# A change to a kernel

A Trainium2 kernel in raw Bass. Each change is traced through the code before it is run; then its result is given, and at the end why.

## The inputs

From the reference program:

~~~python
D_MODEL = 1024
BATCH = 1
SEQ = 1024
DEPTH = 1
CHUNK = 64
N_META = 16
D_MIX = D_MODEL
D_A = D_MIX // 2
HEAD_A = 64
H_A = D_A // HEAD_A
LORA_W = 64
LORA_A = 64
LORA_G = 128
DECAY_SCALE = math.exp(-0.5)
GN_EPS_A = 64e-5
D_B = D_MIX - D_A
H_B = 4
HEAD_B = D_B // H_B
ROPE_BASE = 10000.0
GN_EPS_B = 1e-5
P_A = 3 * D_A + LORA_W + LORA_A + LORA_G
P_B = 4 * D_B
P_IN = P_A + P_B
N_GROUPS = 4
EXPERTS_PER_GROUP = 8
N_EXPERTS = N_GROUPS * EXPERTS_PER_GROUP
TOP_K = 2
D_EXPERT = 512
MOE_BLOCK = 128
NORM_EPS = 1e-6
kernel_name = 'hybrid_rwkv7_retention_hmoe'
_drawn_inputs = setup_inputs
def setup_inputs(seed: int = 0) -> dict:
    key = jax.random.key(seed)
    ks = iter(jax.random.split(key, 32))
    f32 = jnp.float32
    nrm = lambda shape, scale: jax.random.normal(next(ks), shape, f32) * scale
    D = D_MODEL
    return {
        'x': nrm((BATCH, SEQ, D), 1.0),
        'meta_tokens': nrm((N_META, D), 1.0),
        'norm_mix': 1.0 + nrm((DEPTH, D), 0.02),
        'w_in': nrm((DEPTH, D, P_IN), D ** -0.5),
        'shift_mu': jax.random.uniform(next(ks), (DEPTH, P_A), f32, 0.1, 0.9),
        'decay_w0': jax.random.uniform(next(ks), (DEPTH, D_A), f32, -3.0, 3.0),
        'decay_up': nrm((DEPTH, LORA_W, D_A), 0.5 * LORA_W ** -0.5),
        'iclr_a0': nrm((DEPTH, D_A), 0.5),
        'iclr_up': nrm((DEPTH, LORA_A, D_A), 0.5 * LORA_A ** -0.5),
        'gate_up': nrm((DEPTH, LORA_G, D_A), LORA_G ** -0.5),
        'k_k': 0.85 + nrm((DEPTH, D_A), 0.05),
        'k_a': 1.0 + nrm((DEPTH, D_A), 0.05),
        'r_k': nrm((DEPTH, D_A), 0.1),
        'ln_w_a': 1.0 + nrm((DEPTH, D_A), 0.02),
        'ln_b_a': nrm((DEPTH, D_A), 0.02),
        'gn_w_b': 1.0 + nrm((DEPTH, D_B), 0.02),
        'w_out': nrm((DEPTH, D_MIX, D), D_MIX ** -0.5),
        'norm_ffn': 1.0 + nrm((DEPTH, D), 0.02),
        'router_group_w': nrm((DEPTH, D, N_GROUPS), D ** -0.5),
        'router_group_b': nrm((DEPTH, N_GROUPS), 0.01),
        'router_expert_w': nrm((DEPTH, D, N_EXPERTS), D ** -0.5),
        'router_expert_b': nrm((DEPTH, N_EXPERTS), 0.01),
        'moe_w_gate': nrm((DEPTH, N_EXPERTS, D, D_EXPERT), D ** -0.5),
        'moe_w_up': nrm((DEPTH, N_EXPERTS, D, D_EXPERT), D ** -0.5),
        'moe_w_down': nrm((DEPTH, N_EXPERTS, D_EXPERT, D), D_EXPERT ** -0.5),
        'norm_final': 1.0 + nrm((D,), 0.02),
    }
def setup_inputs(seed=0):
    import zlib
    import numpy as np
    out = dict(_drawn_inputs(seed))
    spreads = {}
    factors = {'k_k': 12.132,
     'ln_w_a': 11.381,
     'ln_b_a': 12.337,
     'gn_w_b': 9.553,
     'router_group_b': 19.445,
     'router_expert_b': 21.707,
     'norm_final': 7.85,
     'norm_ffn': 3.857}
    for name, (base, spread) in spreads.items():
        noise = np.random.default_rng([zlib.crc32(name.encode()), seed]).standard_normal(out[name].shape)
        drawn = base * np.exp(spread * noise) if base else spread * noise
        out[name] = __import__('jax').numpy.asarray(drawn.astype(out[name].dtype))
    for name, factor in factors.items():
        out[name] = (out[name] * factor).astype(out[name].dtype)
    return out
~~~

## The kernel

This version passes the check below. Parts that the changes do not touch are left out, as marked.

~~~python
from contextlib import ExitStack
import math
import numpy as np
import concourse.bass as bass
from concourse import mybir
F32, F32R, I32 = mybir.dt.float32, mybir.dt.float32r, mybir.dt.int32
ACT = mybir.ActivationFunctionType
ALU = mybir.AluOpType
X = mybir.AxisListType.X
P = 128
D = 1024
KD = D // P
SEQ = 1024
N_META = 16
NT = SEQ // P + 1
NTX = SEQ // P
TOK = N_META + SEQ
ROWS = NT * P
C = 64
# ... lines 20 to 23 left out
N_GROUPS, PER_GROUP, NE = 4, 8, 32
NR = N_GROUPS + NE
DE = 512
KE = DE // P
DECAY = math.exp(-0.5)
EXTRA = (2 * SEQ - 1) // P
NBLK = NE + EXTRA
# ... lines 31 to 129 left out
def layer(nc, d, out):
    with ExitStack() as top:
        sems = {}
        def sem(name):
            if name not in sems:
                sems[name] = nc.alloc_semaphore(name=name)
            return sems[name]
# ... lines 137 to 140 left out
        def tile(stack, name, shape, dt=F32):
            return stack.enter_context(nc.sbuf_tensor(name, shape, dt))
        scr = lambda name, shape, dt=F32: nc.dram_tensor(name, shape, dt, kind="Internal").ap()
# ... lines 144 to 146 left out
        h2_dram = scr("h2_rows", (SEQ, D))
        u2_dram = scr("u2_rows", (SEQ, D))
        y_dram = scr("y_slots", (NBLK * P, D))
        ps = top.enter_context(nc.psum_tensor("ps", [P, 8, 512], F32))
# ... lines 151 to 158 left out
        def two_names(stack, name, shape, dt, other, other_shape, other_dt=F32):
# ... lines 160 to 174 left out
def project(nc, d, env):
    sem, tile, ps, ident, consts, half, cst = (env[k] for k in ("sem", "tile", "ps", "ident", "consts", "half", "cst"))
    two_names, fm_dram, tm_dram, tm_meta_dram, decay = (env[k] for k in ("two_names", "fm_dram", "tm_dram", "tm_meta_dram", "decay"))
    with ExitStack() as s:
# ... lines 179 to 183 left out
        h_in, u, gain = [tm[:, b, :] for b in range(3)], [tm[:, 3 + b, :] for b in range(2)], tm[:, 5, :]
# ... lines 185 to 245 left out
        with nc.Block() as block:
            @block.sync
            def _(sp):
# ... lines 249 to 252 left out
                def load_x(t):
                    if t >= 3:
                        sp.wait_ge(sem("u_ready"), t - 2)
                    sp.dma_start(h_in[t % 3], x[(t - 1) * P:t * P, :]).then_inc(sem(f"h_loaded{t % 3}"), 16)
# ... lines 257 to 271 left out
                sp.dma_start(h_in[0][0:N_META, :], d["meta_tokens"]).then_inc(sem("h_loaded0"), 16)
# ... lines 273 to 288 left out
                for n in range(1, NB):
# ... lines 290 to 331 left out
                    if n in (16, 18, 20, 22):
# ... lines 333 to 335 left out
                        for a, rows in ((0, rope_1[p][0]), (1, rope_2[p][0])):
                            for h in range(2):
                                sp.dma_start(fm_rows(name, 2 * p + h)[a * C:(a + 1) * C, N_META:TOK],
                                             rows[h * C:(h + 1) * C, N_META:TOK]).then_inc(sem(f"rope_stored{p}"), 16)
# ... lines 340 to 368 left out
            def _(act):
# ... lines 370 to 377 left out
                def high(t):
                    w = N_META if t == 0 else P
                    b_ = 3 + 2 * (t % 2)
                    act.wait_ge(sem("u_turned"), t + 1)
                    act.activation(u_hi[:, :, tile_cols(t)].rearrange("p (a k) t -> p a k t", a=2),
                                   ps[:, b_:b_ + 2, 0:4 * w].rearrange("p a (k t) -> p a k t", k=4),
                                   ACT.Copy).then_inc(sem("u_hi_ready"), 1)
                def split(n):
# ... lines 386 to 388 left out
                    act.activation(w_hi[n % 3][:], w_raw[n % 3][:], ACT.Copy).then_inc(sem("w_hi_ready"), 1)
# ... lines 390 to 414 left out
                def after_loras(q):
                    act.wait_ge(sem("tw_ready"), 3 * (q + 1))
                    act.activation(tw[:], tw[:], ACT.Copy, bias=1.0).then_inc(sem("log_w_ready"), 1)
# ... lines 418 to 429 left out
                def exps(q):
# ... lines 431 to 435 left out
                    act.activation(decay[:, q, 0:2 * NTX], e_x[:, :, C], ACT.Copy).then_inc(sem("decay_kept"), 1)
                    act.activation(decay[:, q, 2 * NTX:], e_m[:, N_META:], ACT.Copy).then_inc(sem("decay_kept"), 1)
                def spread_rnorm(q):
# ... lines 439 to 441 left out
                    act.activation(rnx.rearrange("p (t h c) -> p t h c", h=2, c=C),
                                   rn[:, 1:NT, :].unsqueeze(3).to_broadcast([P, NTX, 2, C]), ACT.Copy).then_inc(sem("rnx_ready"), 1)
                def turned(name, dst, stored):
# ... lines 445 to 448 left out
                    act.activation(dst[:, 0:4, :], ps[:, 5 + i % 2, :].rearrange("p (t c) -> p t c", c=P), ACT.Copy
                                   ).then_inc(sem(f"tm_{name[0]}_ready"), 1)
# ... lines 451 to 502 left out
                def plain(n, r_, dst):
                    c0, c1 = RANGES[r_]
                    act.wait_ge(sem("z_ready"), UNIT_NO[n, r_] + 1)
                    act.activation(dst[:, c0:c1], z_of(n, r_), ACT.Copy).then_inc(sem("zr_done"), 1)
# ... lines 507 to 606 left out
            def _(dve):
# ... lines 608 to 625 left out
                def low_rows(t):
# ... lines 627 to 629 left out
                    dve.tensor_tensor(four(u_lo[:, :, tile_cols(t)]), ps[:, b_:b_ + 2, 0:4 * w].rearrange("p a (k t) -> p a k t", k=4),
                                      four(u_hi[:, :, tile_cols(t)].bitcast(F32)), ALU.subtract).then_inc(sem("u_lo_ready"), 1)
                def low(n):
                    dve.wait_ge(sem("w_hi_ready"), n + 1)
                    dve.tensor_tensor(w_lo[n % 3][:], w_raw[n % 3][:], w_hi[n % 3][:].bitcast(F32), ALU.subtract
                                      ).then_inc(sem("w_lo_ready"), 1)
# ... lines 636 to 676 left out
                def turned(name, dst, stored):
# ... lines 678 to 681 left out
                    dve.tensor_copy(dst[:, 4:8, :], ps[:, 5 + i % 2, :].rearrange("p (t c) -> p t c", c=P)
                                    ).then_inc(sem(f"tm_{name[0]}_ready"), 1)
# ... lines 684 to 720 left out
                def removal(q):
                    for f in range(2):
                        i = FILL["rn", q, f]
                        dve.wait_ge(sem("filled"), i + 1)
                        cols = slice(N_META + 512 * f, N_META + 512 * (f + 1))
# ... lines 726 to 788 left out
                def rope(j):
                    p, cols = j % 2, slice(N_META if j < 2 else 0, TOK)
# ... lines 791 to 804 left out
                    for dst, z, table in ((o1, za, cos), (t1, zb, sin), (o2, za, sin), (t2, zb, cos)):
                        dve.tensor_tensor(dst[:, cols], z[:, cols], table[:, cols], ALU.mult).then_inc(sem("rope_products"), 1)
                    dve.wait_ge(sem("rope_products"), 4 * j + 2)
                    dve.tensor_tensor(o1[:, cols], o1[:, cols], t1[:, cols], ALU.subtract).then_inc(sem("rope_ready"), 1)
                    dve.wait_ge(sem("rope_products"), 4 * j + 4)
                    dve.tensor_tensor(o2[:, cols], o2[:, cols], t2[:, cols], ALU.add).then_inc(sem("rope_ready"), 1)
# ... lines 811 to 922 left out
            def _(pe):
                pe.wait_ge(sem("consts_loaded"), 16)
                def turn(t):
# ... lines 926 to 929 left out
                    for k_ in range(KD):
                        last = pe.transpose(ps[:, b_ + k_ // 4, (k_ % 4) * w:(k_ % 4 + 1) * w],
                                            u[t % 2][0:w, k_ * P:(k_ + 1) * P], ident[0:w, 0:w])
                    last.then_inc(sem("u_turned"), 1)
# ... lines 934 to 950 left out
                def lora_ups(q, r_):
# ... lines 952 to 957 left out
                    for half_, bank in ((0, 3), (1, 4)):
                        rows = slice(half_ * C, (half_ + 1) * C)
# ... lines 960 to 977 left out
                def bank_of(fill):
                    i = FILL[fill]
                    if i >= 2:
# ... lines 981 to 987 left out
                        else:
                            pe.wait_ge(sem(f"tm_{kind}_ready"), 2 * rest[0] + 2)
# ... lines 990 to 1099 left out
def mix(nc, d, env):
    sem, tile, ps, ident, cst = (env[k] for k in ("sem", "tile", "ps", "ident", "cst"))
    fm_dram, tm_dram, tm_meta_dram, h2_dram, u2_dram, y_dram, half, logits, decay = (
# ... lines 1103 to 1106 left out
    with ExitStack() as s:
        def sb(name, *shape):
            return tile(s, name, [P, *shape])
# ... lines 1110 to 1114 left out
        h_in, h2, u2, u2_t = sb("h_res", D), sb("h2", D), sb("u2", D), sb("u2_t", KD, P)
        mixed_a, mixed_b = sb("mixed_a", 4, P), [sb(f"mixed_b{b}", 4, P) for b in range(2)]
        ld_t, ld, lo, ak_t, rb_t, rk_t, l2, l2_t, l4, l4_t, inv, x_m, x_t, x2_t, x_p, q_m, rz_t, y = (
# ... lines 1118 to 1158 left out
        with nc.Block() as block:
            @block.sync
            def _(sp):
                def load_fm(t, first, last):
                    cols = slice(N_META + (t - 1) * P, N_META + t * P)
                    a, b = 4 * FM_NAMES.index(first), 4 * FM_NAMES.index(last) + 4
                    sp.dma_start(fm[t % 2][:, a:b, :], fm_dram[:, a:b, cols]).then_inc(sem(f"fm_{first}_loaded{t % 2}"), 16)
# ... lines 1166 to 1169 left out
                def load_h(t):
                    sp.dma_start(h_in[:], d["x"][(t - 1) * P:t * P, :]).then_inc(sem("h_res_loaded"), 16)
                def store_h2(n):
                    sp.wait_ge(sem("h2_ready"), 2 * n)
                    sp.dma_start(h2_dram[(n - 1) * P:n * P, :], h2[:]).then_inc(sem("h2_stored"), 16)
# ... lines 1175 to 1195 left out
                for i in range(EXTRA):
                    sp.dma_start(y_dram[(NE + i) * P:(NE + i + 1) * P, :], zero).then_inc(sem("zero_stored"), 16)
# ... lines 1198 to 1239 left out
            def _(act):
                def copy(dst, src, after, count, done):
                    act.wait_ge(sem(after), count)
                    act.activation(dst, src, ACT.Copy).then_inc(sem(done), 1)
# ... lines 1244 to 1247 left out
                def mean_square(n):
# ... lines 1249 to 1251 left out
                    act.activation(u2[:], h2[:], ACT.Square, scale=D ** -0.5, accum_out=stat[:, 7, 2:3]).then_inc(sem("h2_mean_square"), 1)
# ... lines 1253 to 1266 left out
                def body(t):
# ... lines 1268 to 1308 left out
            def _(dve):
                dve.memset(zero, 0.0).then_inc(sem("zeroed"), 1)
                def tt(dst, a, b, op, done):
                    dve.tensor_tensor(dst, a, b, op).then_inc(sem(done), 1)
# ... lines 1313 to 1364 left out
                def residual(n, c):
                    cols = slice(c * 512, (c + 1) * 512)
# ... lines 1367 to 1384 left out
                def step(ins):
                    route_steps[0] += 1
                    ins.then_inc(sem("route_step"), 1)
                    dve.wait_ge(sem("route_step"), route_steps[0])
# ... lines 1389 to 1422 left out
                def rows(n, bank=6):
# ... lines 1424 to 1484 left out
                def body(t):
# ... lines 1486 to 1614 left out
            def _(pe):
# ... lines 1616 to 1733 left out
                def turn_u2(n):
                    pe.wait_ge(sem("u2_ready"), n)
                    turn4(6, u2[:, 0:512]).then_inc(sem("u2_turned0"), 1)
                    turn4(7, u2[:, 512:D]).then_inc(sem("u2_turned1"), 1)
# ... lines 1738 to 1785 left out
                def body(t):
# ... lines 1787 to 1863 left out
                    chunks(3, [(lo, inv)]).then_inc(sem("x_t_done"), 1)
                    chunks(4, [(inv, lo)]).then_inc(sem("x_m_done"), 1)
# ... lines 1866 to 1944 left out
def dispatch_and_experts(nc, d, out, env):
    sem, tile, ps, ident = (env[k] for k in ("sem", "tile", "ps", "ident"))
    two_names, cst = env["two_names"], env["route_cst"]
    h2_dram, u2_dram, y_dram, half, logits = (env[k] for k in ("h2_dram", "u2_dram", "y_dram", "half", "logits"))
    hot, e_max, r_of, slot_row, count = (env[k] for k in ("hot", "e_max", "r_of", "slot_row", "count"))
    NTR = NT - 1
    with ExitStack() as outer:
        slots = tile(outer, "slots", [P, 2, NTR], I32)
        weight = tile(outer, "weight", [P, 2, NTR])
        extra = tile(outer, "extra", [1, 1 + EXTRA], I32)
        rows_at = -(-nc.sbuf_base // 32) * 32
# ... lines 1956 to 1964 stand in the diff
            def sb(name, *shape):
                return tile(s, name, [P, *shape])
            h_at = -(-nc.sbuf_base // 32) * 32
# ... lines 1968 to 1974 stand in the diff
            x_rows = [sb(f"x_rows{b}", D) for b in range(2)]
            x_hi, x_lo = (tile(s, n, [P, KD, P], F32R) for n in ("x_hi", "x_lo"))
            hid_hi, hid_lo = (tile(s, n, [P, KE, P], F32R) for n in ("hid_hi", "hid_lo"))
            act_t, hid = sb("act_t", DE), sb("hid", DE)
            y_out = [sb(f"y_out{b}", D) for b in range(2)]
            more_row = tile(s, "more_row", [P, 1], I32)
            gain = sb("norm_final_rows", D)
            rms = sb("rms", 3, NTR)
            g_max, g_exp, g_prob, e_gap, e_ratio = sb("g_max", NTR), sb("g_exp", NTR, N_GROUPS), sb("g_prob", NTR), sb("e_gap", NTR), sb("e_ratio", NTR)
# ... lines 1984 to 1989 stand in the diff
            def run_pairs(eng, body, count):
                body(0, 0, 0, True, False)
                body(1, 1, 0, False, False)
                with eng.Fori(1, count // 2 - 1) as i:
                    body(2 * i, 0, i, False, False)
# ... lines 1995 to 2006 stand in the diff
                @block.sync
                def _(sp):
                    for b in range(2):
                        sp.dma_start(gate_raw[b][:], one(wg_v, b)).then_inc(sem(f"w_gate_loaded{b}"), 16)
                        sp.dma_start(up_raw[b][:], one(wu_v, b)).then_inc(sem(f"w_up_loaded{b}"), 16)
                        sp.dma_start(down_raw[b][:], one(wd_v, b)).then_inc(sem(f"w_down_loaded{b}"), 16)
                    sp.dma_start(gain[:], d["norm_final"].partition_broadcast(P)).then_inc(sem("last_gain_loaded"), 16)
                    def gate_up(e, b):
                        sp.wait_ge(sem("gate_done"), e - 1)
                        sp.dma_start(gate_raw[b][:], one(wg_v, e)).then_inc(sem(f"w_gate_loaded{b}"), 16)
                        sp.wait_ge(sem("up_done"), e - 1)
                        sp.dma_start(up_raw[b][:], one(wu_v, e)).then_inc(sem(f"w_up_loaded{b}"), 16)
                    def down(e, b):
                        sp.wait_ge(sem("down_done"), e - 1)
                        sp.dma_start(down_raw[b][:], one(wd_v, e)).then_inc(sem(f"w_down_loaded{b}"), 16)
# ... lines 2022 to 2024 left out
                    with sp.Fori(2, NE // 2) as i:
                        gate_up(2 * i, 0)
                        down(2 * i - 1, 1)
                        gate_up(2 * i + 1, 1)
                        down(2 * i, 0)
                    down(NE - 1, 1)
                    def more(n):
                        sp.wait_ge(sem("down_done"), n + NE - 1)
                        sp.wait_ge(sem("up_done"), n + NE - 1)
                        e = sp.value_load(extra[0:1, bass.ds(n, 1)], min_val=0, max_val=NE - 1)
                        sp.dma_start(gate_raw[0][:], one(wg_v, e)).then_inc(sem("more_w_loaded"), 16)
                        sp.dma_start(up_raw[0][:], one(wu_v, e)).then_inc(sem("more_w_loaded"), 16)
                        sp.dma_start(down_raw[0][:], one(wd_v, e)).then_inc(sem("more_w_loaded"), 16)
# ... lines 2038 to 2048 stand in the diff
                    def bring_x(e):
                        if e >= 2:
                            pool.wait_ge(sem("x_turned"), e - 1)
                        pool.indirect_dma_start(x_rows[e % 2][:], None, u2_dram, bass.IndirectOffsetOnAxis(ap=slot_row[:, e:e + 1], axis=0)
# ... lines 2053 to 2058 stand in the diff
                    bring_x(0)
                    bring_x(1)
                    low("gate", 0)
                    for e in range(NE):
                        if e + 2 < NE:
                            bring_x(e + 2)
                        low("up", e)
                        if e >= 1:
                            low("down", e - 1)
                        if e + 1 < NE:
                            low("gate", e + 1)
                    low("down", NE - 1)
                    def more(n):
                        pool.wait_ge(sem("x_rows_loaded1"), 16 * NE // 2)
# ... lines 2073 to 2088 stand in the diff
                                           ).then_inc(sem("rms_ready"), 1)
                    AHEAD = 5
                    for t in range(AHEAD):
                        bring_y(t)
                    for t in range(NTR):
                        root(t)
                        if t + AHEAD < NTR:
                            bring_y(t + AHEAD)
                @block.scalar
                def _(act):
                    def high(name, e, b):
                        raw, lo, hi, cut = matrices[name]
                        if not is_first(e):
                            act.wait_ge(sem(f"{name}_done"), e)
                        act.activation(hi[:], raw[b][:], ACT.Copy).then_inc(sem(f"{name}_hi_ready"), 1)
                    def turned_x(e):
                        act.wait_ge(sem("x_turned"), e + 1)
                        act.activation(x_hi[:], ps[:, 4:6, :].rearrange("p a (k t) -> p (a k) t", t=P), ACT.Copy
                                       ).then_inc(sem("x_hi_ready"), 1)
                    def gated(e):
                        act.wait_ge(sem("gate_done"), e + 1)
# ... lines 2110 to 2116 stand in the diff
                        if not (isinstance(e, int) and e < 2):
                            act.wait_ge(sem(f"y_stored{b}"), 16 * n)
                        act.activation(y_out[b][:], ps[:, 6:8, :].rearrange("p a c -> p (a c)"), ACT.Copy).then_inc(sem("y_evacuated"), 1)
                        act.wait_ge(sem("y_evacuated"), e + 1)
                        act.dma_start(y_dram[bass.ds(e * P, P), :], y_out[b][:]).then_inc(sem(f"y_stored{b}"), 16)
                    def body(e, b, n, first, last):
                        if not (isinstance(e, int) and e < 2):
                            finish(e - 2, b, n - 1)
                        if not first:
                            act.wait_ge(sem(f"w_down_loaded{1 - b}"), 16 * (n + b))
                            high("down", e - 1, 1 - b)
# ... lines 2128 to 2130 left out
                        if not last:
                            act.wait_ge(sem(f"w_gate_loaded{1 - b}"), 16 * (n + b + 1))
                            high("gate", e + 1, 1 - b)
                            turned_x(e + 1)
                            act.wait_ge(sem(f"w_up_loaded{1 - b}"), 16 * (n + b + 1))
                            high("up", e + 1, 1 - b)
# ... lines 2137 to 2140 left out
                    act.wait_ge(sem("w_gate_loaded0"), 16)
                    high("gate", 0, 0)
                    act.wait_ge(sem("w_up_loaded0"), 16)
# ... lines 2144 to 2154 stand in the diff
                        act.wait_ge(sem("more_w_loaded"), n * 48)
                        for name in ("gate", "up", "down"):
                            high(name, e, 0)
                        turned_x(e)
                        gated(e)
                        turned_hid(e)
                        act.wait_ge(sem("down_done"), n + NE)
                        act.activation(y_out[0][:], ps[:, 6:8, :].rearrange("p a c -> p (a c)"), ACT.Copy).then_inc(sem("y_evacuated"), 1)
                    over_extra(act, more)
                    for t in range(NTR):
                        act.wait_ge(sem("h3_ready"), t + 1)
                        act.activation(y_in[:, 0, t, :], h_in[:, t, :], ACT.Square, scale=D ** -0.5, accum_out=rms[:, 0, t:t + 1]
                                       ).then_inc(sem("last_mean_square"), 1)
                        if t >= 1:
                            act.wait_ge(sem("out_ready"), t)
                            act.dma_start(out[(t - 1) * P:t * P, :], y_in[:, 1, t - 1, :]).then_inc(sem("out_stored"), 16)
                    act.wait_ge(sem("out_ready"), NTR)
                    act.dma_start(out[(NTR - 1) * P:NTR * P, :], y_in[:, 1, NTR - 1, :]).then_inc(sem("out_stored"), 16)
                @block.vector
                def _(dve):
# ... lines 2175 to 2180 stand in the diff
                    def turned_x(e):
                        dve.wait_ge(sem("x_hi_ready"), e + 1)
                        dve.tensor_tensor(x_lo[:], ps[:, 4:6, :].rearrange("p a (k t) -> p (a k) t", t=P), x_hi[:].bitcast(F32),
# ... lines 2184 to 2191 stand in the diff
                            dve.wait_ge(sem("hid_turned"), e)
                        dve.scalar_tensor_tensor(hid[:], act_t[:], 1.0, ps[:, 0, :], ALU.add, ALU.mult).then_inc(sem("hid_half"), 1)
                    def whole_hid(e):
# ... lines 2195 to 2197 left out
                    def body(e, b, n, first, last):
                        low("up", e, b)
                        if not first:
                            low("down", e - 1, 1 - b)
                            turned_hid(e - 1)
                        half_hid(e)
# ... lines 2204 to 2209 stand in the diff
                        left_steps[0] += 1
                        ins.then_inc(sem("left_step"), 1)
                        dve.wait_ge(sem("left_step"), left_steps[0])
                    def tt(dst, a, b, op):
                        step(dve.tensor_tensor(dst, a, b, op))
                    def red(dst, a, op=ALU.add):
                        step(dve.tensor_reduce(dst, a, X, op))
                    def over_last(ap, w):
                        return ap.unsqueeze(2).to_broadcast([P, ap.shape[1], w])
                    def every(ap, n):
                        return ap.unsqueeze(1).to_broadcast([P, n, ap.shape[1]])
                    def weights():
                        gl = logits[:, :, 0:N_GROUPS]
                        red(g_max[:], gl, ALU.max)
                        dve.tensor_tensor(g_exp[:], gl, over_last(g_max[:], N_GROUPS), ALU.subtract).then_inc(sem("g_exp_in"), 1)
                        dve.tensor_tensor(e_gap[:], e_max[:, 1], e_max[:, 0], ALU.subtract).then_inc(sem("e_gap_ready"), 1)
# ... lines 2226 to 2232 left out
                    def extra_blocks():
# ... lines 2234 to 2242 left out
                        step(dve.tensor_scalar(base_gap[:], more_start[:], float(P), float((NE - 1) * P), ALU.mult, ALU.add))
                        tt(base_gap[:], base_gap[:], cst("slot_base"), ALU.subtract)
                    def slots_of(j):
                        tt(e_pick[:], hot[:, j], every(cst("slot_base"), NTR), ALU.mult)
                        red(s_of[:], e_pick[:])
                        tt(e_pick[:], hot[:, j], every(base_gap[:], NTR), ALU.mult)
                        red(g_of[:], e_pick[:])
                        tt(s_of[:], s_of[:], r_of[:, j], ALU.add)
                        step(dve.tensor_scalar(is_over[:], r_of[:, j], float(P), None, ALU.is_ge, ALU.bypass))
                        tt(g_of[:], g_of[:], is_over[:], ALU.mult)
# ... lines 2253 to 2259 stand in the diff
                        tt(from_block[:], over_last(entry(slot_f[:]), EXTRA + 1), every(cst("block_at"), 2 * NTR), ALU.is_ge)
                        tt(in_extra[:], from_block[:, :, 0:EXTRA], from_block[:, :, 1:EXTRA + 1], ALU.subtract)
                        for j in range(2):
                            of_j = in_extra[:, j * NTR:(j + 1) * NTR, :]
                            tt(of_j, of_j, over_last(cst("row_no"), EXTRA), ALU.mult)
                        dve.tensor_tensor(is_slot[:], over_last(in_slot[:], P), every(cst("slot_no"), 2 * NTR), ALU.is_equal
                                          ).then_inc(sem("extra_entries_ready"), 1)
                    def extra_rows():
                        dve.wait_ge(sem("extra_rows_done"), 1)
                        dve.tensor_copy(slot_row[:, NE:NBLK], ps[:, 3, 0:EXTRA]).then_inc(sem("extra_rows_ready"), 1)
                        dve.wait_ge(sem("extra_rows_ready"), 1)
                    weights()
                    extra_blocks()
                    low("gate", 0, 0)
                    turned_x(0)
                    for e in range(NE):
                        body(e, e % 2, e // 2, e == 0, e == NE - 1)
                        if e == NE - 6:
                            slots_of(0)
                        if e == NE - 5:
# ... lines 2280 to 2288 stand in the diff
                        for name in ("gate", "up", "down"):
                            low(name, e, 0, whole=True)
                        turned_x(e)
# ... lines 2292 to 2305 stand in the diff
                                                 ).then_inc(sem("out_ready"), 1)
                    dve.wait_ge(sem("last_gain_loaded"), 16)
                    add_rows(0)
                    for t in range(NTR):
                        dve.wait_ge(sem("last_mean_square"), t + 1)
                        dve.tensor_scalar(rms[:, 1, t:t + 1], rms[:, 0, t:t + 1], 1e-6, None, ALU.add, ALU.bypass
                                          ).then_inc(sem("rms_in"), 1)
                        if t + 1 < NTR:
# ... lines 2314 to 2316 left out
                def _(pe):
# ... lines 2318 to 2324 left out
                    def product(bank, a_hi, a_lo, hi, lo, ks, cols=slice(None)):
                        for k in range(ks):
                            for i, (a, w) in enumerate(((a_hi, hi), (a_hi, lo), (a_lo, hi))):
                                mm = pe.matmul(ps[:, bank, :], a[:, k, :], w[:, k, cols],
                                               start=(k == 0 and i == 0), stop=(k == ks - 1 and i == 2))
                        return mm
                    def gate(e, b):
# ... lines 2332 to 2337 left out
                        product(0, x_hi, x_lo, gate_hi, gate_lo[b], KD).then_inc(sem("gate_done"), 1)
                    def up(e, b):
# ... lines 2340 to 2343 left out
                        product(1, x_hi, x_lo, up_hi, up_lo[b], KD).then_inc(sem("up_done"), 1)
                    def turn_hid(e):
                        pe.wait_ge(sem("hid_ready"), e + 1)
# ... lines 2347 to 2353 stand in the diff
                        pe.wait_ge(sem("down_lo_ready"), e + 1)
# ... lines 2355 to 2360 stand in the diff
                        for i in range(2 * NTR):
                            mm = pe.matmul(ps[:, 3, 0:EXTRA], is_slot[:, i, :], in_extra[:, i, :], start=(i == 0), stop=(i == 2 * NTR - 1))
                        mm.then_inc(sem("extra_rows_done"), 1)
                    def body(e, b, n, first, last):
                        pe.wait_ge(sem("gate_lo2_ready"), e + 1)
                        gate(e, b)
                        if not first:
                            turn_hid(e - 1)
                        pe.wait_ge(sem("up_lo2_ready"), e + 1)
                        up(e, b)
                        if not last:
                            pe.wait_ge(sem(f"x_rows_loaded{1 - b}"), 16 * (n + 1 + b))
# ... lines 2373 to 2384 stand in the diff
                    def more(n):
                        e = n + (NE - 1)
                        pe.wait_ge(sem("more_x_loaded"), n * 16)
                        turn_x(e, 0)
                        gate(e, 0)
# ... lines 2390 to 2396 stand in the diff
def kernel(**inputs):
    import concourse.bacc as bacc
# ... lines 2399 to 2402 left out
    columns = np.concatenate([block_columns(*b) for b in BLOCKS])
    features = lambda a: a.reshape(-1, P).T
    fm_params = [features(inputs["shift_mu"][0][columns[:SHIFTED * P]])] + [features(inputs[n][0]) for n in FM_ROWS]
    arrays["fm_params"] = np.ascontiguousarray(np.concatenate(fm_params, 1))
    for name in _NAMES:
        if name == "shift_mu" or name in FM_ROWS:
            continue
        a = np.ascontiguousarray(inputs[name])
        if name not in ("meta_tokens", "norm_final"):
# ... lines 2412 to 2417 stand in the diff
        data[name] = nc.dram_tensor("in_" + name, a.shape, mybir.dt.from_np(a.dtype), kind="ExternalInput").ap()
    out = nc.dram_tensor("out_rows", (SEQ, D), F32, kind="ExternalOutput").ap()
    layer(nc, data, out)
    r = run_bass_kernel_spmd(nc, [{"in_" + n: a for n, a in arrays.items()}], core_ids=[0])
    return r.results[0]["out_rows"].reshape(1, SEQ, D)
~~~

## The check

Each version is built for the chip and then run in the instruction-level simulator with its race detector on. The run must end, and the outputs must be finite and agree with the reference within bounds. A version can fail by a data race, a semaphore race, a deadlock, NaN or inf, wrong values, a read of memory that it has not written, or a refusal by the build. The simulator fills memory that was never written with NaN and refuses most reads of bytes that still belong to an earlier tile.

## Change 1, to the kernel above

~~~diff
--- before.py
+++ after.py
@@ -1956,9 +1956,9 @@
         gate_lo, gate_raw = zip(*(two_names(outer, f"gate_lo{b}", [P, KD, DE], F32R, f"gate_raw{b}", [P, KD, DE]) for b in range(2)))
         up_lo, up_raw = zip(*(two_names(outer, f"up_lo{b}", [P, KD, DE], F32R, f"up_raw{b}", [P, KD, DE]) for b in range(2)))
         down_lo, down_raw = zip(*(two_names(outer, f"down_lo{b}", [P, KE, D], F32R, f"down_raw{b}", [P, KE, D]) for b in range(2)))
-        wg_v = d["moe_w_gate"].rearrange("e (k p) n -> e p k n", p=P)
-        wu_v = d["moe_w_up"].rearrange("e (k p) n -> e p k n", p=P)
-        wd_v = d["moe_w_down"].rearrange("e (k p) n -> e p k n", p=P)
+        wg_v = d["moe_w_gate"]
+        wu_v = d["moe_w_up"]
+        wd_v = d["moe_w_down"]
         def one(view, e):
             return (view[e:e + 1] if isinstance(e, int) else view[bass.ds(e, 1)]).rearrange("a p k n -> p (a k) n")
         with ExitStack() as s:
@@ -1968,7 +1968,8 @@
             gate_hi, up_hi = tile(s, "gate_hi", [P, KD, DE], F32R), tile(s, "up_hi", [P, KD, DE], F32R)
             down_hi = tile(s, "down_hi", [P, KE, D], F32R)
             assert NTR * D <= 2 * KD * DE and 2 * NTR * D <= 4 * KD * DE
-            h_in = nc.alloc_sbuf_tensor_at("h_last", [P, NTR, D], F32, offset=h_at)
+            h_in = nc.alloc_sbuf_tensor_at("h_last", [P, NTR, D], F32, offset=h_at + 4 * KD * DE)
+            down_hi_last = nc.alloc_sbuf_tensor_at("down_hi_last", [P, KE, D], F32R, offset=h_at)
             y_in = nc.alloc_sbuf_tensor_at("y_last", [P, 2, NTR, D], F32, offset=rows_at)
             matrices = {"gate": (gate_raw, gate_lo, gate_hi, 6), "up": (up_raw, up_lo, up_hi, 6),
                         "down": (down_raw, down_lo, down_hi, 3)}
@@ -1984,6 +1985,8 @@
             more_blocks, more_start, more_end, base_gap = (sb(n, NE) for n in ("more_blocks", "more_start", "more_end", "base_gap"))
             past, owned, blk = sb("past", NE, 8), sb("owned", EXTRA, NE), sb("blk", EXTRA)
             e_pick, s_of, g_of, is_over, slot_f = sb("e_pick", NTR, NE), sb("s_of", NTR), sb("g_of", NTR), sb("is_over", NTR), sb("slot_f", 2, NTR)
+            first_lower, share, lower_weight = (sb(n, 2, NTR) for n in ("first_lower", "share", "lower_weight"))
+            early = tile(s, "early_slots", [P, NTR], I32)
             full, in_slot = sb("full_blocks", 2 * NTR, 8), sb("in_block", 2 * NTR)
             from_block, in_extra = sb("from_block", 2 * NTR, EXTRA + 1), sb("in_extra", 2 * NTR, EXTRA)
             is_slot = sb("is_slot", 2 * NTR, P)
@@ -1995,12 +1998,16 @@
                     body(2 * i + 1, 1, i, False, False)
                 body(count - 2, 0, count // 2 - 1, False, False)
                 body(count - 1, 1, count // 2 - 1, False, True)
-            def over_extra(eng, body):
+            def over_extra(eng, body, begin=None, end=None):
                 eng.wait_ge(sem("extra_ready"), 1)
                 total = eng.value_load(extra[0:1, 0:1], min_val=0, max_val=EXTRA)
                 with eng.If(total > 0):
+                    if begin:
+                        begin()
                     with eng.Fori(1, total + 1) as n:
                         body(n)
+                    if end:
+                        end()
             def is_first(e):
                 return isinstance(e, int) and e == 0
             with nc.Block() as block:
@@ -2038,11 +2045,17 @@
                         sp.wait_ge(sem("y_evacuated"), n + NE)
                         sp.dma_start(y_dram[bass.ds((n + (NE - 1)) * P, P), :], y_out[0][:]).then_inc(sem("more_y_stored"), 16)
                         sp.wait_ge(sem("more_y_stored"), n * 16)
-                    over_extra(sp, more)
-                    sp.sem_inc(sem("more_over"), 1)
                     sp.wait_ge(sem("up_done"), NE)
+                    sp.wait_ge(sem("down_done"), NE - 1)
                     for t in range(NTR):
                         sp.dma_start(h_in[:, t, :], h2_dram[t * P:(t + 1) * P, :]).then_inc(sem(f"h_last_loaded{t}"), 16)
+                    def early_over():
+                        sp.wait_ge(sem("h_early"), NTR)
+                    def residual_again():
+                        for t in range(NTR):
+                            sp.dma_start(h_in[:, t, :], h2_dram[t * P:(t + 1) * P, :]).then_inc(sem("h_again_loaded"), 16)
+                    over_extra(sp, more, early_over, residual_again)
+                    sp.sem_inc(sem("more_over"), 1)
                     sp.wait_ge(sem("out_stored"), 16 * NTR)
                 @block.gpsimd
                 def _(pool):
@@ -2053,6 +2066,8 @@
                                                 ).then_inc(sem(f"x_rows_loaded{e % 2}"), 16)
                     def low(name, e):
                         raw, lo, hi, cut = matrices[name]
+                        if name == "down" and e == NE - 1:
+                            hi = down_hi_last
                         pool.wait_ge(sem(f"{name}_hi_ready"), e + 1)
                         pool.tensor_tensor(lo[e % 2][:, cut:, :], raw[e % 2][:, cut:, :], hi[:, cut:, :].bitcast(F32),
                                            ALU.subtract).then_inc(sem(f"{name}_lo2_ready"), 1)
@@ -2073,16 +2088,26 @@
                         pool.wait_ge(sem("more_row_ready"), n)
                         pool.indirect_dma_start(x_rows[0][:], None, u2_dram, bass.IndirectOffsetOnAxis(ap=more_row[:, 0:1], axis=0)
                                                 ).then_inc(sem("more_x_loaded"), 16)
-                    over_extra(pool, more)
+                    def bring_lower(t, index, rows, loaded):
+                        pool.indirect_dma_start(y_in[:, 0, t, :], None, rows, bass.IndirectOffsetOnAxis(ap=index, axis=0)
+                                                ).then_inc(sem(loaded), 16)
+                    def lower_again():
+                        pool.wait_ge(sem("more_over"), 1)
+                        pool.wait_ge(sem("y_stored1"), 16 * (NE // 2 + 1))
+                        for t in range(NTR):
+                            bring_lower(t, slots[:, 0, t:t + 1], y_dram, "lower_again_loaded")
                     pool.wait_ge(sem("y_stored0"), 16 * NE // 2)
-                    pool.wait_ge(sem("y_stored1"), 16 * NE // 2)
+                    pool.wait_ge(sem("y_stored1"), 16 * (NE // 2 - 1))
+                    pool.wait_ge(sem("slots_ready"), 1)
+                    for t in range(NTR):
+                        bring_lower(t, early[:, t:t + 1], y_dram[0:(NE - 1) * P, :], f"lower_loaded{t}")
+                    over_extra(pool, more, None, lower_again)
+                    pool.wait_ge(sem("y_stored1"), 16 * (NE // 2 + 1))
                     pool.wait_ge(sem("more_over"), 1)
-                    pool.wait_ge(sem("slots_ready"), 1)
                     def bring_y(t):
-                        for j in range(2):
-                            pool.indirect_dma_start(y_in[:, j, t, :], None, y_dram,
-                                                    bass.IndirectOffsetOnAxis(ap=slots[:, j, t:t + 1], axis=0)
-                                                    ).then_inc(sem(f"y_in_loaded{t}"), 16)
+                        pool.indirect_dma_start(y_in[:, 1, t, :], None, y_dram,
+                                                bass.IndirectOffsetOnAxis(ap=slots[:, 1, t:t + 1], axis=0)
+                                                ).then_inc(sem(f"upper_loaded{t}"), 16)
                     def root(t):
                         pool.wait_ge(sem("rms_in"), t + 1)
                         pool.tensor_tensor(rms[:, 2, t:t + 1], rms[:, 1, t:t + 1], half[:, 0:1], ALU.pow
@@ -2110,7 +2135,7 @@
                         act.activation(act_t[:], ps[:, 0, :], ACT.Tanh, scale=0.5).then_inc(sem("act_t_ready"), 1)
                     def turned_hid(e):
                         act.wait_ge(sem("hid_turned"), e + 1)
-                        act.activation(hid_hi[:], ps[:, 2, :].rearrange("p (k t) -> p k t", t=P), ACT.Copy
+                        act.activation(x_hi[:, 0:KE, :] if isinstance(e, int) and e == NE - 1 else hid_hi[:], ps[:, 2, :].rearrange("p (k t) -> p k t", t=P), ACT.Copy
                                        ).then_inc(sem("hid_hi_ready"), 1)
                     def finish(e, b, n):
                         act.wait_ge(sem("down_done"), e + 1)
@@ -2144,11 +2169,17 @@
                     high("up", 0, 0)
                     turned_x(0)
                     run_pairs(act, body, NE)
+                    act.wait_ge(sem("w_down_loaded1"), 16 * (NE // 2))
+                    act.activation(down_hi_last[:], down_raw[1][:], ACT.Copy).then_inc(sem("down_hi_ready"), 1)
+                    turned_hid(NE - 1)
                     finish(NE - 2, 0, NE // 2 - 1)
-                    act.wait_ge(sem("w_down_loaded1"), 16 * (NE // 2))
-                    high("down", NE - 1, 1)
-                    turned_hid(NE - 1)
-                    finish(NE - 1, 1, NE // 2 - 1)
+                    act.wait_ge(sem("y_stored1"), 16 * (NE // 2 - 1))
+                    for c in range(2):
+                        cols = slice(c * 512, (c + 1) * 512)
+                        act.wait_ge(sem("down_done" if c else "last_half_done"), NE if c else 1)
+                        act.activation(y_out[1][:, cols], ps[:, c, :], ACT.Copy).then_inc(sem("y_evacuated" if c else "last_half_out"), 1)
+                        act.wait_ge(sem("y_evacuated" if c else "last_half_out"), NE if c else 1)
+                        act.dma_start(y_dram[(NE - 1) * P:NE * P, cols], y_out[1][:, cols]).then_inc(sem("y_stored1"), 16)
                     act.wait_ge(sem("y_stored0"), 16 * NE // 2)
                     def more(n):
                         e = n + (NE - 1)
@@ -2175,6 +2206,8 @@
                     def low(name, e, b, whole=False):
                         raw, lo, hi, cut = matrices[name]
                         cut = None if whole else cut
+                        if name == "down" and isinstance(e, int) and e == NE - 1:
+                            hi = down_hi_last
                         dve.wait_ge(sem(f"{name}_hi_ready"), e + 1)
                         dve.tensor_tensor(lo[b][:, :cut, :], raw[b][:, :cut, :], hi[:, :cut, :].bitcast(F32),
                                           ALU.subtract).then_inc(sem(f"{name}_lo_ready"), 1)
@@ -2184,8 +2217,8 @@
                                           ALU.subtract).then_inc(sem("x_lo_ready"), 1)
                     def turned_hid(e):
                         dve.wait_ge(sem("hid_hi_ready"), e + 1)
-                        dve.tensor_tensor(hid_lo[:], ps[:, 2, :].rearrange("p (k t) -> p k t", t=P), hid_hi[:].bitcast(F32),
-                                          ALU.subtract).then_inc(sem("hid_lo_ready"), 1)
+                        hi, lo = (x_hi[:, 0:KE, :], x_lo[:, 0:KE, :]) if isinstance(e, int) and e == NE - 1 else (hid_hi[:], hid_lo[:])
+                        dve.tensor_tensor(lo, ps[:, 2, :].rearrange("p (k t) -> p k t", t=P), hi.bitcast(F32), ALU.subtract).then_inc(sem("hid_lo_ready"), 1)
                     def half_hid(e):
                         dve.wait_ge(sem("act_t_ready"), e + 1)
                         if not is_first(e):
@@ -2204,6 +2237,8 @@
                         if not last:
                             low("gate", e + 1, 1 - b)
                             turned_x(e + 1)
+                        else:
+                            low("down", e, b)
                         whole_hid(e)
                     left_steps = [0]
                     def step(ins):
@@ -2253,7 +2288,14 @@
                         tt(slot_f[:, j], s_of[:], g_of[:], ALU.add)
                     def extra_entries():
                         entry = lambda ap: ap.rearrange("p j t -> p (j t)")
-                        dve.tensor_copy(slots[:], slot_f[:]).then_inc(sem("slots_ready"), 1)
+                        tt(first_lower[:, 0], slot_f[:, 0], slot_f[:, 1], ALU.is_le)
+                        tt(first_lower[:, 1], slot_f[:, 0], slot_f[:, 1], ALU.is_gt)
+                        for j in range(2):
+                            tt(share[:], weight[:], first_lower[:] if j == 0 else first_lower[:, ::-1], ALU.mult)
+                            tt(lower_weight[:, j], share[:, 0], share[:, 1], ALU.add)
+                        step(dve.tensor_tensor(slots[:, 0], slot_f[:, 0], slot_f[:, 1], ALU.min))
+                        step(dve.tensor_tensor(slots[:, 1], slot_f[:, 0], slot_f[:, 1], ALU.max))
+                        dve.tensor_scalar(early[:], slots[:, 0], float((NE - 1) * P - 1), None, ALU.min, ALU.bypass).then_inc(sem("slots_ready"), 1)
                         tt(full[:], over_last(entry(r_of[:]), 8), every(cst("thresholds"), 2 * NTR), ALU.is_ge)
                         red(in_slot[:], full[:])
                         step(dve.scalar_tensor_tensor(in_slot[:], in_slot[:], float(-P), entry(r_of[:]), ALU.mult, ALU.add))
@@ -2280,9 +2322,20 @@
                             slots_of(1)
                         if e == NE - 4:
                             extra_entries()
-                    extra_rows()
-                    low("down", NE - 1, 1)
                     turned_hid(NE - 1)
+                    def add_lower(t, done):
+                        dve.scalar_tensor_tensor(h_in[:, t, :], y_in[:, 0, t, :], lower_weight[:, 0, t:t + 1], h_in[:, t, :], ALU.mult, ALU.add
+                                                 ).then_inc(sem(done), 1)
+                    def lower_again():
+                        dve.wait_ge(sem("h_again_loaded"), 16 * NTR)
+                        dve.wait_ge(sem("lower_again_loaded"), 16 * NTR)
+                        for t in range(NTR):
+                            add_lower(t, "h_again")
+                        dve.wait_ge(sem("h_again"), NTR)
+                    for t in range(NTR):
+                        dve.wait_ge(sem(f"h_last_loaded{t}"), 16)
+                        dve.wait_ge(sem(f"lower_loaded{t}"), 16)
+                        add_lower(t, "h_early")
                     def more(n):
                         e = n + (NE - 1)
                         dve.tensor_copy(more_row[:], slot_row[:, bass.ds(n + (NE - 1), 1)]).then_inc(sem("more_row_ready"), 1)
@@ -2292,14 +2345,13 @@
                         half_hid(e)
                         whole_hid(e)
                         turned_hid(e)
-                    over_extra(dve, more)
+                    over_extra(dve, more, extra_rows, lower_again)
                     def add_rows(t):
-                        dve.wait_ge(sem(f"h_last_loaded{t}"), 16)
-                        dve.wait_ge(sem(f"y_in_loaded{t}"), 32)
-                        for j in range(2):
-                            dve.scalar_tensor_tensor(h_in[:, t, :], y_in[:, j, t, :], weight[:, j, t:t + 1], h_in[:, t, :], ALU.mult, ALU.add
-                                                     ).then_inc(sem("h3_ready" if j else "h3_first"), 1)
-                            dve.wait_ge(sem("h3_ready" if j else "h3_first"), t + 1)
+                        dve.wait_ge(sem("h_early"), t + 1)
+                        dve.wait_ge(sem(f"upper_loaded{t}"), 16)
+                        dve.scalar_tensor_tensor(h_in[:, t, :], y_in[:, 1, t, :], lower_weight[:, 1, t:t + 1], h_in[:, t, :], ALU.mult, ALU.add
+                                                 ).then_inc(sem("h3_ready"), 1)
+                        dve.wait_ge(sem("h3_ready"), t + 1)
                     def last_norm(t):
                         dve.wait_ge(sem("rms_ready"), t + 1)
                         dve.scalar_tensor_tensor(y_in[:, 1, t, :], h_in[:, t, :], rms[:, 2, t:t + 1], gain[:], ALU.mult, ALU.mult
@@ -2347,7 +2399,12 @@
                         for k in range(KE):
                             mm = pe.transpose(ps[:, 2, k * P:(k + 1) * P], hid[:, k * P:(k + 1) * P], ident)
                         mm.then_inc(sem("hid_turned"), 1)
-                    def down(e, b):
+                    def last_down(e, b):
+                        for name in ("hid_hi", "hid_lo", "down_hi", "down_lo", "down_lo2"):
+                            pe.wait_ge(sem(f"{name}_ready"), e + 1)
+                        product(0, x_hi, x_lo, down_hi_last, down_lo[b], KE, slice(0, 512)).then_inc(sem("last_half_done"), 1)
+                        product(1, x_hi, x_lo, down_hi_last, down_lo[b], KE, slice(512, D)).then_inc(sem("down_done"), 1)
+                    def down(e, b, between=None):
                         pe.wait_ge(sem("hid_hi_ready"), e + 1)
                         pe.wait_ge(sem("hid_lo_ready"), e + 1)
                         pe.wait_ge(sem("down_hi_ready"), e + 1)
@@ -2355,6 +2412,8 @@
                         if not is_first(e):
                             pe.wait_ge(sem("y_evacuated"), e)
                         product(6, hid_hi, hid_lo, down_hi, down_lo[b], KE, slice(0, 512))
+                        if between:
+                            between()
                         product(7, hid_hi, hid_lo, down_hi, down_lo[b], KE, slice(512, D)).then_inc(sem("down_done"), 1)
                     def extra_rows():
                         pe.wait_ge(sem("extra_entries_ready"), 1)
@@ -2373,12 +2432,9 @@
                             turn_x(e + 1, 1 - b)
                         if not first:
                             pe.wait_ge(sem("down_lo2_ready"), e)
-                            down(e - 1, 1 - b)
+                            down(e - 1, 1 - b, (lambda: turn_hid(e)) if last else None)
                         if last:
-                            extra_rows()
-                            turn_hid(e)
-                            pe.wait_ge(sem("down_lo2_ready"), e + 1)
-                            down(e, b)
+                            last_down(e, b)
                     pe.wait_ge(sem("x_rows_loaded0"), 16)
                     turn_x(0, 0)
                     run_pairs(pe, body, NE)
@@ -2390,7 +2446,7 @@
                         up(e, 0)
                         turn_hid(e)
                         down(e, 0)
-                    over_extra(pe, more)
+                    over_extra(pe, more, extra_rows)
 _NAMES = ['x', 'meta_tokens', 'norm_mix', 'w_in', 'shift_mu', 'decay_w0', 'decay_up', 'iclr_a0', 'iclr_up', 'gate_up',
           'k_k', 'k_a', 'r_k', 'ln_w_a', 'ln_b_a', 'gn_w_b', 'w_out', 'norm_ffn', 'router_group_w', 'router_group_b',
           'router_expert_w', 'router_expert_b', 'moe_w_gate', 'moe_w_up', 'moe_w_down', 'norm_final']
@@ -2412,6 +2468,8 @@
             a = a[0]
         if name == "w_in":
             a = np.ascontiguousarray(a[:, columns].reshape(KD, P, NB, P).transpose(2, 1, 0, 3))
+        if name in ("moe_w_gate", "moe_w_up", "moe_w_down"):
+            a = np.ascontiguousarray(a.reshape(NE, -1, P, a.shape[-1]).transpose(0, 2, 1, 3))
         arrays[name] = a
     data = {}
     for name, a in arrays.items():
~~~

### Trace

1. The diff in order.
 - Expert weight views: the rearrange moves from device to host; `one` keeps its `"a p k n -> p (a k) n"`.
 - `h_last` moves up by `4 * KD * DE`; the new name `down_hi_last` sits at `h_at`.
 - New tiles `first_lower`, `share`, `lower_weight`, `early`.
 - `over_extra` gains `begin` and `end` inside the `If`.
 - sp: h_in loads move ahead of the extra blocks; `early_over` and `residual_again` added.
 - pool: lower rows gathered early into `y_in[:, 0]`, again after extras; upper rows gathered last.
 - act: the last down half goes to `down_hi_last`, the last hid to `x_hi`, and the last evacuation uses banks 0 and 1.
 - dve: same substitutions; `low("down", 31)` precedes `whole_hid(31)`; slots become min/max; early adds.
 - pe: `last_down`, `between`; `extra_rows` only if there are extras.
 - Host: weights transposed to e, p, k, n.

2. Host layout. After `a = a[0]`, gate is (32, 1024, 512); reshape gives (32, 8, 128, 512), and the transpose (32, 128, 8, 512). Row k*128+p lands at [e, p, k], exactly the old view. Down is (32, 128, 4, 1024). Does merging `(a k)` work? The slice has a of size 1 with stride 524288 and k of size 8 with stride 512. A general merge would need a stride of 4096, but a size-1 axis is never stepped, so the result is well defined. Whether the builder insists on the stride is not printed; the meaning is right.

3. Addresses. Each expert weight tile is 16 KiB per partition. From `rows_at`: gate0, gate1, up0, up1, down0, down1. `y_in` is 64 KiB: j=0 covers gate0 and gate1, j=1 covers up0 and up1. From `h_at`: gate_hi, up_hi, down_hi. `h_in` is 32 KiB at `h_at + 16384`, so it is up_hi and down_hi exactly. `down_hi_last` is gate_hi. New tiles take 3*64+32 = 224 bytes, small.

4. Does act overwrite gate_hi too soon? The write `act.activation(down_hi_last[:], down_raw[1][:]...)` follows `run_pairs`. `gated(31)` waits `gate_done` 32, and no call to it is printed after the loop; its call in `body` is in left-out lines 2128 to 2130 or nearby. The removed text had none after the loop either, so it runs within body 31. `gate_done` 32 covers PE, and PE had waited `gate_lo2_ready` 32 and (within left-out waits) the dve half. The old bytes are free. `down_raw[1]` is loaded: `w_down_loaded1` at 256 is the 16th load.

5. Cycle check on the tail. PE body 31: gate, turn_hid(30), up, then down(30). down(30) waits `y_evacuated` 30, given by finish(29) in act body 31. Product 6 issues, then turn_hid(31) waits `hid_ready` 32. dve: turned_hid(30), half_hid(31), low("down",31) waiting `down_hi_ready` 32, whole_hid(31). Act gives count 32 after body 31 without needing down(30); sp's load of expert 31 waits only `down_done` 30. So PE proceeds, product 7 gives `down_done` 31, and act, having done turned_hid(31), enters finish(30). No cycle.

6. Bank 2 under `between`. turn_hid(31) overwrites bank 2 after down(30) waited hid_hi_ready and hid_lo_ready 31, the two readers. Bank 6's group ended with its stop before it. Closed.

7. x_hi as hid_hi. Act writes `x_hi[:, 0:KE, :]` after `hid_turned` 32. The Trainium skill's TensorE page states matmuls complete in program order, so gate(31) and up(31) have read x_hi and x_lo. dve writes x_lo after `hid_hi_ready` 32. Dtypes are F32R as before. `last_down` waits all five counts at 32, and `product` reads k 0..3 only.

8. Banks 0 and 1. Bank 0 readers: tanh(31) and half_hid(31); bank 1 reader: whole_hid(31). All precede `hid_ready` 32, hence turn_hid(31), hence last_down. Act reads bank 0 after `last_half_done` while PE writes bank 1: different banks, which the skill's PSUM page permits. The next gate, of expert 32, needs gate_hi count 33, which act issues after both evacuations. Down(32) waits `y_evacuated` 32: 31 from finish plus one from c=1. The count agrees.

9. y_stored1. Blocks 1..29 odd are 15 stores, 240. Act waits 240 before writing y_out[1], so the two half stores start later; together they give 272 = 16*17. Pool's 240 cannot be met by partial later increments; its 272 is the full sum. y_stored0 at 256 covers block 30, whose store follows `down_done` 31.

10. Early gather. Pool writes gate0/gate1 after block 30's store, so gate(31), the last reader, is over. Source `y_dram[0:3968]` is disjoint from act's store to rows 3968..4095. Indices are `early = min(lower, 3967)`, in bounds. Is a clamp ever wrong? With total 0, the two distinct experts' slots lie in distinct blocks, so the lower one is at most block 30 and is unclamped. With total above 0 everything is gathered again.

11. h_in early load. sp waits `up_done` 32 and `down_done` 31. up_hi and down_hi have no later reader, since expert 31 uses gate_hi. dve adds after both load semaphores. Closed by `sp.wait_ge(sem("down_done"), NE - 1)`.

12. Extras, n=1. sp waits `h_early` 8 before loading gate_raw0 (over y_in[:, 0]). The act writes to up_hi/down_hi follow `more_w_loaded`. Thus early reads of h_in and y_in are finished. gate_hi is rewritten only after `down_done` 32. PE and dve both run `extra_rows` in `begin`; `extra_entries_ready` came at trip 28, and bank 3 is not used by experts. dve's slot_row copy precedes more_row's read and is waited. A middle n repeats old waits. At the end sp has waited `more_y_stored` 16n, reloads h_in, then signals `more_over`; pool then gathers from full y_dram; dve waits 128 and 128, adds, waits `h_again` 8. sp's signal depends on no pool step that waits for it, so no cycle.

13. Weights. first_lower rows are [s0<=s1], [s0>s1]. j=0: w0*[s0<=s1]+w1*[s0>s1], the lower slot's weight. j=1 with `[:, ::-1]` gives the upper's. Equal slots do not arise. `::-1` is a step of -1 along a free dimension; the slicer's support is unseen. Values up to about 6015 are exact in fp32, and `early` is read from int32 slots after the `step` wait. `weight` is written in left-out lines of `weights()`, called at the start; many waited steps on the in-order engine follow.

14. Final part. bring_y writes up0/up1 after `more_over`, which follows `up_done`. `add_rows` waits `upper_loaded`; `h_in` carries the early or repeated add, both waited. Act's Square overwrites `y_in[:, 0, t]` after `h3_ready`, past both lower reads. last_norm writes `y_in[:, 1, t]` after the mean square, past add_rows.

15. Semaphores: about 13 more names (eight lower_loaded, six singles, less h3_first). The total cannot be formed from the printed lines.

16. Weighing. No fault follows from the printed lines. The riskiest new access is the early gather and h_in load over weight tiles, closed by `y_stored0` 256, `down_done` 31 and sp's wait on `h_early`. What remains is builder acceptance of the size-1 merge, the reversed slice and the semaphore count. The forecast is a pass.

Verdict before the run: it passes the check (chance of passing: 80 in 100).

### Result

The version passed the check. It also gave the right result on a Trainium2 chip.

## Why change 1 passed

A near version failed with a data race:

~~~text
RaceCondition: Single-core race (core 0)
WRITE(hid_hi) without proper synchronization with prior op READ(hid_hi) which is PE instruction #9739, but this WRITE is only synchronized with PE instructions through #9737.
Prior Instruction I-13652 :  PE Matmult out=[dt.float32@ps_set+3584:[[4096, 128], [1, 512]]] in=[dt.float32r@down_lo0_set+512:[[4096, 128], [1, 512]], dt.float32r@hid_hi_set:[[512, 128], [1, 128]]] start_tensor_calc=False stop_tensor_calc=False tile_size=(128, 128) tile_position=(0, 0) 
[cut]
~~~

From that version to this one:

~~~diff
--- before.py
+++ after.py
@@ -2136,5 +2136,5 @@
                     def turned_hid(e):
                         act.wait_ge(sem("hid_turned"), e + 1)
-                        act.activation(hid_hi[:], ps[:, 2, :].rearrange("p (k t) -> p k t", t=P), ACT.Copy
+                        act.activation(x_hi[:, 0:KE, :] if isinstance(e, int) and e == NE - 1 else hid_hi[:], ps[:, 2, :].rearrange("p (k t) -> p k t", t=P), ACT.Copy
                                        ).then_inc(sem("hid_hi_ready"), 1)
                     def finish(e, b, n):
@@ -2218,6 +2218,6 @@
                     def turned_hid(e):
                         dve.wait_ge(sem("hid_hi_ready"), e + 1)
-                        dve.tensor_tensor(hid_lo[:], ps[:, 2, :].rearrange("p (k t) -> p k t", t=P), hid_hi[:].bitcast(F32),
-                                          ALU.subtract).then_inc(sem("hid_lo_ready"), 1)
+                        hi, lo = (x_hi[:, 0:KE, :], x_lo[:, 0:KE, :]) if isinstance(e, int) and e == NE - 1 else (hid_hi[:], hid_lo[:])
+                        dve.tensor_tensor(lo, ps[:, 2, :].rearrange("p (k t) -> p k t", t=P), hi.bitcast(F32), ALU.subtract).then_inc(sem("hid_lo_ready"), 1)
                     def half_hid(e):
                         dve.wait_ge(sem("act_t_ready"), e + 1)
@@ -2403,6 +2403,6 @@
                         for name in ("hid_hi", "hid_lo", "down_hi", "down_lo", "down_lo2"):
                             pe.wait_ge(sem(f"{name}_ready"), e + 1)
-                        product(0, hid_hi, hid_lo, down_hi_last, down_lo[b], KE, slice(0, 512)).then_inc(sem("last_half_done"), 1)
-                        product(1, hid_hi, hid_lo, down_hi_last, down_lo[b], KE, slice(512, D)).then_inc(sem("down_done"), 1)
+                        product(0, x_hi, x_lo, down_hi_last, down_lo[b], KE, slice(0, 512)).then_inc(sem("last_half_done"), 1)
+                        product(1, x_hi, x_lo, down_hi_last, down_lo[b], KE, slice(512, D)).then_inc(sem("down_done"), 1)
                     def down(e, b, between=None):
                         pe.wait_ge(sem("hid_hi_ready"), e + 1)
~~~

The tightest place is the last pair of experts. `down(e - 1, 1 - b, (lambda: turn_hid(e)) if last else None)` puts the transposes of expert 31 between the two halves of `down` for expert 30. `hid_turned` therefore reaches 32 before `product(7, hid_hi, hid_lo, ...)`, which still reads expert 30's hidden tiles. An act write into `hid_hi` on that count would have nothing ordering it after those reads.

The near version did this. Its message names `WRITE(hid_hi)` against a PE matmult, #9739. Offset 3584 is 7*512, bank 7, and `down_lo0_set+512` is the second column half of expert 30's weights. The write is ordered only through #9737, likely the last transpose carrying the `hid_turned` increment.

In the passing version, expert 31 is split into `x_hi[:, 0:KE, :]` and `x_lo[:, 0:KE, :]`, and `last_down` reads `x_hi, x_lo`. Their last PE readers, `gate(31)` and `up(31)`, are issued before `turn_hid(31)`. The TensorE skill page says matmuls start and complete in program order, so `hid_turned` at 32 covers those reads. In the old order `down(30)` was wholly issued before `turn_hid(31)`, which made reuse of `hid_hi` safe. The rule, that a completion count covers only the instructions up to the one carrying it, comes from the message and the code.

The trace in hindsight. The forecast was right. Step 7 decided it: it placed the `x_hi` write after `hid_turned` 32 and showed that the last readers, `gate(31)` and `up(31)`, come before it. It did not say why `hid_hi` would be unsafe there, although step 6 had already placed `turn_hid(31)` between products 6 and 7.



The result settles the doubts left open in steps 2, 13 and 15: the size-1 merge, the slice `[:, ::-1]` and the semaphore total were all accepted. Step 4 rested on left-out lines for `gated(31)` and for the dve wait before the gate product, and step 13 on left-out lines for `weight`.

To carry over. When an instruction carrying a completion count is moved between two products, list every buffer that the later product still reads, and check that no write released by that count lands in one of them.
